# A change to a kernel

A Trainium2 kernel in Tile. Each change is traced through the code before it is run; then its result is given, and at the end why.

## The inputs

From the reference program:

~~~python
D_MODEL = 1024
BATCH = 1
SEQ = 1024
DEPTH = 1
CHUNK = 64
N_META = 16
Q_BLOCK = 128
N_PAD = Q_BLOCK - N_META
PREFIX = N_PAD + N_META
MIX_WIDTH = D_MODEL
RET_HEADS = 4
RET_DV = (MIX_WIDTH // 2) // RET_HEADS
RET_DK = RET_DV // 2
FOX_HEADS = 8
FOX_DH = (MIX_WIDTH // 2) // FOX_HEADS
D_FF = 2816
CONV_W = 3
ROPE_BASE = 10000.0
EPS = 1e-6
NEG = -1e30
RET_QK = RET_HEADS * RET_DK
RET_V = RET_HEADS * RET_DV
FOX_W = FOX_HEADS * FOX_DH
SPLIT_POINTS = (RET_QK, 2 * RET_QK, 2 * RET_QK + RET_V, 2 * RET_QK + 2 * RET_V,
                2 * RET_QK + 2 * RET_V + FOX_W, 2 * RET_QK + 2 * RET_V + 2 * FOX_W,
                2 * RET_QK + 2 * RET_V + 3 * FOX_W)
IN_WIDTH = 2 * RET_QK + 2 * RET_V + 3 * FOX_W + FOX_HEADS
kernel_name = "hymba_retention_fox_convffn_block"
_drawn_inputs = setup_inputs
def setup_inputs(seed: int = 0) -> dict:
    key = jax.random.key(seed)
    ks = jax.random.split(key, 13)
    f32 = jnp.float32
    return {
        "x": jax.random.normal(ks[0], (BATCH, SEQ, D_MODEL), f32),
        "meta_tokens": jax.random.normal(ks[1], (N_META, D_MODEL), f32),
        "attn_norm_g": 1.0 + 0.02 * jax.random.normal(ks[2], (DEPTH, D_MODEL), f32),
        "w_in": jax.random.normal(ks[3], (DEPTH, D_MODEL, IN_WIDTH), f32) * D_MODEL ** -0.5,
        "fox_forget_b": jax.random.uniform(ks[4], (DEPTH, FOX_HEADS), f32, 1.0, 5.0),
        "ret_norm_g": 1.0 + 0.02 * jax.random.normal(ks[5], (DEPTH, RET_V), f32),
        "w_out": jax.random.normal(ks[6], (DEPTH, MIX_WIDTH, D_MODEL), f32) * MIX_WIDTH ** -0.5,
        "ffn_norm_g": 1.0 + 0.02 * jax.random.normal(ks[7], (DEPTH, D_MODEL), f32),
        "w_up": jax.random.normal(ks[8], (DEPTH, D_MODEL, 2 * D_FF), f32) * D_MODEL ** -0.5,
        "conv_w": jax.random.normal(ks[9], (DEPTH, CONV_W, D_FF), f32) * CONV_W ** -0.5,
        "conv_b": 0.02 * jax.random.normal(ks[10], (DEPTH, D_FF), f32),
        "w_down": jax.random.normal(ks[11], (DEPTH, D_FF, D_MODEL), f32) * D_FF ** -0.5,
        "final_norm_g": 1.0 + 0.02 * jax.random.normal(ks[12], (D_MODEL,), f32),
    }
def setup_inputs(seed=0):
    import zlib
    import numpy as np
    out = dict(_drawn_inputs(seed))
    spreads = {}
    factors = {'attn_norm_g': 2.919,
     'ret_norm_g': 6.514,
     'ffn_norm_g': 4.136,
     'conv_b': 6.086,
     'final_norm_g': 2.891}
    for name, (base, spread) in spreads.items():
        noise = np.random.default_rng([zlib.crc32(name.encode()), seed]).standard_normal(out[name].shape)
        drawn = base * np.exp(spread * noise) if base else spread * noise
        out[name] = __import__('jax').numpy.asarray(drawn.astype(out[name].dtype))
    for name, factor in factors.items():
        out[name] = (out[name] * factor).astype(out[name].dtype)
    return out
~~~

## The kernel

This version passes the check below. Parts that the changes do not touch are left out, as marked.

~~~python
from contextlib import ExitStack, nullcontext
import numpy as np
import concourse.bass as bass
import concourse.tile as tile
from concourse import mybir
from concourse.bass import bass_isa
from concourse._compat import with_exitstack
F32 = mybir.dt.float32
F32R = mybir.dt.float32r
AF = mybir.ActivationFunctionType
ALU = mybir.AluOpType
PSUM = bass.MemoryType.PSUM
DRAM = bass.MemoryType.DRAM
P = 128
NM = 16
NF = 1024
NT = NM + NF
Q0 = 14
NQ = NT - Q0
KT = 8
NH_R = 4
NH_F = 8
NFT = 22
EPS = 1e-6
NEG = -1e30
CH_T = [(0, 346), (346, 348), (694, 346)]
CH_Q = [(0, 342), (342, 342), (684, 342)]
TT = [(0, NM)] + [(NM + P * j, P) for j in range(8)]
KTILES = [(P * j, min(P, NT - P * j)) for j in range(9)]
S_AG, S_FG, S_LG, S_RG = 0, 8, 16, 24
S_CW, S_CB, S_FB, S_END = 28, 94, 116, 124
FX = {}
# ... lines 33 to 41 left out
CHUNKS = [(14, 242), (256, 256), (512, 256), (768, 272)]
CW = 272
XG = [0, NM + 256, NM+512, NM+768, NT]
# ... lines 45 to 51 left out
RV = 3
# ... lines 53 to 57 left out
RB = 2
# ... lines 59 to 71 left out
SUME = [255, 0, 0]
OUTE = [127, 8, 66]
@with_exitstack
def tile_hymba_block(ctx, tc, xt, wrv0, wrv1, wft, wout, wup, wdn, small, cst, rope, dtab, out):
    nc = tc.nc
    act, dve, pool, pe, sp = nc.scalar, nc.vector, nc.gpsimd, nc.tensor, nc.sync
    def f(t):
        return t.bitcast(F32)
    def mk(es, name, bufs=1, **kw):
        return es.enter_context(tc.tile_pool(name=name, bufs=bufs, reuse_waits="tile", **kw))
    cp = mk(ctx, "const")
    dr = ctx.enter_context(tc.tile_pool(name="dram", bufs=1, space=DRAM))
    eps_ = ExitStack()
    pj = mk(eps_, "psj", 3, space=PSUM)
    pq = mk(eps_, "psq", 3, space=PSUM)
    pv = mk(eps_, "psv", 2, space=PSUM)
    names = {id(pj): "psj", id(pq): "psq", id(pv): "psv"}
    mix_d = [dr.tile([P, NQ], F32, name=f"mix{k}") for k in range(KT)]
    def bank(pl):
        n = names[id(pl)]
        return pl.tile([P, 512], F32, tag=n, name=n)
    sm = cp.tile([P, S_END], F32, name="sm")
    idf = cp.tile([P, P], F32, name="idf")
# ... lines 95 to 106 stand in the diff
    def rstd(d, n, src, scale, pl):
        pc, fc = (104, 10) if n == NT else (114, 9)
        ps = bank(pl)
        for c in range(fc):
            pe.matmul(ps[:pc, c:c + 1], lhsT=src[:, c::fc], rhs=ones, start=True, stop=True)
        r = cp.tile([P, 10], F32, tag="rst", name="rst", bufs=2)
        act.activation(r[:pc, :fc], ps[:pc, :fc], AF.Sqrt, bias=epsc[:pc], scale=scale)
        dve.reciprocal(r[:pc, :fc], r[:pc, :fc])
        sp.dma_start(d.rearrange("o (p c) -> (o p) c", c=fc), r[:pc, :fc])
    sp_ = mk(ctx, "st", 2)
    wa = ExitStack()
    xp = mk(wa, "xp")
    xh = xp.tile([P, KT, NT], F32R, name="xh")
    xl = xp.tile([P, KT, NT], F32R, name="xl")
    rb = xp.tile([P, NT], F32, name="rb")
    wf = mk(wa, "wf", 2)
    wge = ExitStack()
    wg = mk(wge, "wg", 2)
    def stage(nm, dt=F32):
        return sp_.tile([P, NT], dt, tag="st", name=nm)
    def load_ft(name, eng_lo, after=None):
        off = FX[name]
        hs, ls = [], []
        for half in range(2):
            raw = wf.tile([P, 520], F32, tag="raw", name="f_raw", bufs=RB)[:, :512]
            with tc.issue_after(after.ins) if after is not None else nullcontext():
                sp.dma_start(raw, wft[:, off + half * 512:off + (half + 1) * 512])
            h = wg.tile([P, 4, P], F32R, tag="fh", name="f_hi")
            l = wg.tile([P, 4, P], F32R, tag="fl", name="f_lo")
            split(h, l, raw.rearrange("p (a b) -> p a b", b=P), eng_lo)
            hs.append(h)
            ls.append(l)
        return hs, ls
    def proj_t(unit, chunks, t0):
        hs, ls = unit
        pss = [bank(pj) for _ in chunks]
        for k in range(KT):
            w_h, w_l = hs[k // 4][:, k % 4, :], ls[k // 4][:, k % 4, :]
# ... lines 145 to 149 left out
    def proj_n(wt, k, ps, t0, c0, w):
        w_h, w_l = wt[k]
# ... lines 152 to 155 left out
    def load_rv(p, wr, pool_, k):
        w = RVW[p]
        raw = pool_.tile([P, 520], F32, tag="raw", name="rv_raw", bufs=RV)
        sp.dma_start(raw[:, :w], (wrv0, wrv1)[p][:, k * w:(k + 1) * w])
        h = wr.tile([P, 520], F32R, tag="rh", name="rv_hi", bufs=8)
        l = wr.tile([P, 520], F32R, tag="rl", name="rv_lo", bufs=8)
        split(h[:, :w], l[:, :w], raw[:, :w], (dve if RVE == "dve" or (RVE == "mix" and k % 2) else pool) if p == 0 else (dve, pool)[W1[k]])
        return h, l
    def forget_gates(bb, z):
        n = 9 * NH_F
        zf = z.rearrange("p a b -> p (a b)")
        t1, t2, t3, t4 = [bb.tile([P, n], F32, tag=f"fg{i}", name=f"fg{i}") for i in range(4)]
        dve.scalar_tensor_tensor(t1, zf, -1.0, zf, op0=ALU.mult, op1=ALU.max)
        act.activation(t1, t1, AF.Exp, scale=-1.0)
        dve.tensor_scalar(t2, t1, 1.0, None, op0=ALU.add)
        dve.tensor_scalar(t3, t2, -1.0, None, op0=ALU.add)
        dve.tensor_scalar(t4, t3, 0.0, None, op0=ALU.is_equal)
        act.activation(t2, t2, AF.Ln)
        dve.tensor_tensor(t2, t2, t4, op=ALU.add)
        dve.tensor_tensor(t3, t3, t4, op=ALU.add)
        dve.reciprocal(t3, t3)
        dve.tensor_tensor(t1, t1, t3, op=ALU.mult)
        dve.tensor_tensor(t1, t1, t2, op=ALU.mult)
        dve.tensor_scalar(t2, zf, 0.0, None, op0=ALU.min)
        dve.tensor_tensor(t2, t2, t1, op=ALU.subtract)
        tri = bb.tile([P, 2 * P], F32, tag="tri", name="tri")
        sp.dma_start(tri, cst[:, P:3 * P])
        ps = bank(pq)
        pe.matmul(ps[:, :n], lhsT=tri[:, :P], rhs=t2, start=True, stop=True)
        pe.matmul(ps[:, n:2 * n], lhsT=tri[:, P:], rhs=t2, start=True, stop=True)
        cs = bb.tile([P, n], F32, tag="fg3", name="cs")
        cp_ = bb.tile([P, n], F32, tag="fg1", name="cp")
        dve.tensor_scalar(cs, ps[:, :n], -1.0, None, op0=ALU.mult)
        dve.tensor_copy(cp_, ps[:, n:2 * n])
        for j in range(1, 8):
            c = slice(NH_F * j, NH_F * (j + 1))
# ... lines 192 to 201 stand in the diff
        dts = []
        for s in range(2):
            dt = bk.tile([P, 514], F32, tag="dt", name="dt", bufs=2)
            sp.dma_start(dt, dtab[2 * p + s])
            dts.append(dt)
        rss = [bb.tile([P, P], F32, tag="rs", name="rs", bufs=2) for _ in range(2)]
        r2s = [None, None]
        if p == 0:
            z = bk.tile([P, 9, NH_F], F32, tag="z", name="z")
            pool.memset(z, 200.0)
        ev = [0]
        for b in range(4):
            T0 = NM + 256 * b
            js = ([0] if b == 0 else []) + [2 * b + 1, 2 * b + 2]
            g0, g1 = TT[js[0]][0], T0 + 256
            qs = Q0 if b == 0 else T0
            nq_ = g1 - qs
            nqs, nks, vns = {}, {}, {}
            rj = rts[max(i for i in range(len(rts)) if XT[i] <= js[-1])]
            for j in js:
                t0, r = TT[j]
                tb = bk.tile([P, 384], F32, tag="ropet", name="ropet", bufs=3)
                sp.dma_start(tb[:r], rope[p, :r, j * 384:(j + 1) * 384])
                if ps_first is not None and b == 0:
                    ps = ps_first[0][j]
                else:
                    ps = bank(pj)
                    for k in range(KT):
                        proj_n(wt, k, ps, t0, 0, rw)
                y = bk.tile([P, 4, 2, 32], F32, tag="ry", name="ry", bufs=2)
                act.activation(y[:r].rearrange("p a b c -> p (a b c)"), ps[:r, :256], AF.Copy, scale=rj[:r, j:j + 1])
# ... lines 233 to 254 left out
            for nm in ("ka", "qa", "ql", "kb", "qb"):
                ops[nm] = bk.tile([P, CW], F32R, tag=nm, name=nm, bufs=2)
                def src(j, r):
# ... lines 258 to 261 left out
                for j in js:
                    t0, r = TT[j]
# ... lines 264 to 269 left out
            for j in js:
                t0, r = TT[j]
# ... lines 272 to 284 left out
            for s in range(2):
                h = 2 * p + s
                k2, q2, ql = ops["ka" if s == 0 else "kb"], ops["qa" if s == 0 else "qb"], ops["ql"]
# ... lines 288 to 290 left out
                for (j, q_) in keys:
                    t0, r = TT[j]
# ... lines 293 to 305 left out
                po = bank(pv)
# ... lines 307 to 312 left out
                for i, (j, q_) in enumerate(keys):
                    r = TT[j][1]
                    n = g1 - q_
                    o_ = po[:, q_ - qs:nq_]
# ... lines 317 to 321 left out
                if b < 3:
# ... lines 323 to 328 left out
                    R = rss[s]
                    tmp = bb.tile([P, P], F32, tag="rtmp", name="rtmp", bufs=1)
# ... lines 331 to 344 left out
        def fin():
            for s in range(2):
# ... lines 347 to 349 left out
                if RP[p]:
                    rs_ = bb.tile([P, NQ], F32, tag="rss", name="rss")
                    pool.partition_all_reduce(rs_, sq, P, bass_isa.ReduceOp.add)
                    sp.dma_start(ro_d[h], rs_[0:1, :])
                    r = cp.tile([P, 10], F32, tag="rst", name="rst", bufs=2)
                    ro2 = ro_d[h].rearrange("o (p c) -> (o p) c", c=9)
                    sp.dma_start(r[:114, :9], ro2)
                    act.activation(r[:114, :9], r[:114, :9], AF.Sqrt, bias=epsc[:114], scale=1.0 / P)
                    dve.reciprocal(r[:114, :9], r[:114, :9])
                    sp.dma_start(ro2, r[:114, :9])
                else:
                    rstd(ro_d[h], NQ, sq, 1.0 / P, pv)
                if p == 1:
                    sp.dma_start(mix_d[h], ots[s])
            if p == 0:
                forget_gates(bb, z)
        return fin, ots
    eg = ExitStack()
    gp = mk(eg, "gp", 2, side="right")
    ra = ExitStack()
    wr = mk(ra, "wr")
    bk = mk(ra, "bk")
    sp.dma_start(sm, small)
    pool.memset(ones, 1.0)
    pool.memset(epsc, EPS)
    warm = cp.tile([P, 1], F32, name="warm")
    act.activation(warm, ones, AF.Sqrt)
    xs_ = ExitStack()
    xsp = mk(xs_, "xsp", 3)
    acc = stage("acc")
    XW = max(b - a for a, b in zip(XG, XG[1:]))
    lx = []
    wt0 = []
    zt = xsp.tile([P, 640], F32R, name="zt")
# ... lines 384 to 390 stand in the diff
        c0, c1 = XG[gi], XG[gi + 1]
        n = c1 - c0
        xs = xsp.tile([P, XW], F32, tag="xs", name="xs", bufs=XB)[:, :n]
        lx.append(sp.dma_start(xs, xt[:, k * NT + c0:k * NT + c1]))
        if gi == 0:
            wt0.append(load_rv(0, wr, xsp, k))
        g = sm[:, S_AG + k:S_AG + k + 1]
        act.activation(xh[:, k, c0:c1], xs, AF.Copy, scale=g)
        dve.scalar_tensor_tensor(xl[:, k, c0:c1], xs, g, f(xh)[:, k, c0:c1], op0=ALU.mult, op1=ALU.subtract)
        if k == 0:
            act.activation(acc[:, c0:c1], xs, AF.Square)
        else:
            sq = xsp.tile([P, XW], F32, tag="sqx", name="sq", bufs=2)[:, :n]
            if XS[gi] == 0:
                dve.tensor_tensor(sq, xs, xs, op=ALU.mult)
            elif XS[gi] == 1:
                pool.tensor_tensor(sq, xs, xs, op=ALU.mult)
            else:
                act.activation(sq, xs, AF.Square)
            (dve if XAD[gi] == 0 else pool).tensor_tensor(acc[:, c0:c1], acc[:, c0:c1], sq, op=ALU.add)
    def rt_cols(tiles, dst, c0):
        ps = bank(pv)
        for i, (t0, r) in enumerate(tiles):
            m = min(P, NT - t0)
            pe.matmul(ps[:m, i:i + 1], lhsT=acc[:, t0:t0 + m], rhs=ones, start=True, stop=True)
        n = len(tiles)
        parts = [(P, 0, n)] if tiles[-1][0] + P <= NT else [(P, 0, n - 1), (tiles[-1][1], n - 1, n)]
        for m, i, e in parts:
            r_ = dst[:m, c0 + i:c0 + e]
            act.activation(r_, ps[:m, i:e], AF.Sqrt, bias=epsc[:m], scale=1.0 / 1024)
            dve.reciprocal(r_, r_)
    for k in range(KT):
        load_x(k, 0)
        if k == KT - 1:
            rt_cols(TT[:3], rts[0], 0)
        for j in range(3):
            proj_n(wt0, k, ps_first[0][j], TT[j][0], 0, 264)
        for j in range(3):
            proj_n(wt0, k, ps_first[1][j], TT[j][0], 264, 256)
    for gi in range(1, len(rts)):
        for k in range(KT):
            load_x(k, gi)
        rt_cols(TT[XT[gi]:XT[gi + 1]], rts[gi], XT[gi])
    sp.dma_start(idf, cst[:, 0:P])
    dve.tensor_copy(idr, idf)
    ro_d = [dr.tile([1, NQ], F32, name=f"ro{h}") for h in range(4)]
    def norms():
        for i, r in enumerate(rts):
            dve.tensor_copy(r9[:, XT[i]:XT[i + 1]], r[:, XT[i]:XT[i + 1]])
        rb_d = dr.tile([1, NT], F32, name="rb_d")
        ps = bank(pv)
        pe.transpose(ps[:9, :P], r9, idf)
        act.copy(rT, ps[:9, :P])
# ... lines 444 to 455 stand in the diff
    mixg_d = [dr.tile([P, NQ], F32, name=f"mixg{h}") for h in range(7)]
    def gate(h, gt, o, late=False):
        for ps, (a, n) in zip(proj_t(load_ft(f"rg{h}", (dve, pool)[GL[h]], lx[-1] if h == 0 else None), CH_Q, Q0), CH_Q):
            dve.tensor_tensor(gt[:, a:a + n], ps[:, :n], rb[:, Q0 + a:Q0 + a + n], op=ALU.mult)
        act.activation(gt, gt, AF.Silu)
        if late:
            sp.dma_start(o, ro_d[h].to_broadcast([P, NQ]))
            dve.tensor_tensor(gt, gt, o, op=ALU.mult)
            sp.dma_start(o, mix_d[h])
        dve.scalar_tensor_tensor(gt, gt, sm[:, S_RG + h:S_RG + h + 1], o, op0=ALU.mult, op1=ALU.mult)
        sp.dma_start(mixg_d[h] if late else mix_d[h], gt)
    def scale_rows(k):
        raw, rc = stage("sraw")[:, :NQ], stage("src")[:, :NQ]
        sp.dma_start(raw, mix_d[k])
        sp.dma_start(rc, ro_d[k].to_broadcast([P, NQ]))
        dve.tensor_tensor(raw, raw, rc, op=ALU.mult)
        sp.dma_start(mixg_d[k], raw)
    gate(0, stage("gate")[:, :NQ], ots[0])
# ... lines 474 to 520 stand in the diff
            raws[u] = []
            for hf in range(2):
                raw = wf.tile([P, 520], F32, tag="raw", name="f_raw", bufs=RB)[:, :512]
                sp.dma_start(raw, wft[:, off + hf * 512:off + (hf + 1) * 512])
                raws[u].append(raw)
    def w_split(u):
        if u < len(units_w):
            wts[u] = []
            for raw in raws.pop(u):
                h = wg.tile([P, 4, P], F32R, tag="fh", name="f_hi")
# ... lines 531 to 771 stand in the diff
                ma = mk(so, "ma")
# ... lines 773 to 798 stand in the diff
    pj = mk(ctx, "psj", 3, space=PSUM)
    pq = mk(ctx, "psq", 3, space=PSUM)
    pv = mk(ctx, "psv", 2, space=PSUM)
    names.update({id(pj): "psj", id(pq): "psq", id(pv): "psv"})
    fh = ExitStack()
    hp = mk(fh, "hp", side="right")
    hss = [hp.tile([P, 2, NQ], F32R, name=f"hs{d}") for d in range(KT)]
    wo = mk(so, "wo")
    acc2 = wo.tile([P, NQ], F32, name="acc2")
    for d in range(KT):
        raw = wo.tile([P, 1024], F32, tag="raw", name="wo_raw", bufs=2)
        sp.dma_start(raw, wout[d])
        wh = wo.tile([P, 1024], F32R, tag="uh", name="wo_h", bufs=2)
        wl = wo.tile([P, 1024], F32R, tag="ul", name="wo_l", bufs=2)
        split(wh, wl, raw, pool)
        pss = [bank(pj if d % 2 == 0 else pq) for _ in CH_Q]
        for k in range(KT):
            for i, (w_, hl) in enumerate(((wh, 0), (wh, 1), (wl, 0))):
                for ps, (a, n) in zip(pss, CH_Q):
                    pe.matmul(ps[:, :n], lhsT=w_[:, k * P:(k + 1) * P], rhs=ms[k][hl][:, a:a + n],
                              start=(k == 0 and i == 0), stop=(k == KT - 1 and i == 2))
        for ps, (a, n) in zip(pss, CH_Q):
            dve.tensor_tensor(H[d][:, a:a + n], ps[:, :n], H[d][:, a:a + n], op=ALU.add)
        g = sm[:, S_FG + d:S_FG + d + 1]
        act.activation(hss[d][:, 0, :], H[d], AF.Copy, scale=g)
        dve.scalar_tensor_tensor(hss[d][:, 1, :], H[d], g, f(hss[d])[:, 0, :], op0=ALU.mult, op1=ALU.subtract)
        if d == 0:
            act.activation(acc2, H[d], AF.Square)
        else:
            sq = wo.tile([P, NQ], F32, tag="sq3", name="sq3", bufs=2)
            act.activation(sq, H[d], AF.Square)
            (pool if d < 6 else dve).tensor_tensor(acc2, acc2, sq, op=ALU.add)
# ... lines 831 to 837 left out
    def up(ft):
        hs, ls = [], []
        for half in range(2):
            raw = wu.tile([P, 1024], F32, tag="raw", name="u_raw", bufs=1)
# ... lines 842 to 856 left out
        at = fw.tile([P, NQ], F32, tag="at", name="at")
        for ps, (a, n) in zip(pa, CH_Q):
# ... lines 859 to 864 left out
        act.activation(ca, ca, AF.Silu, bias=sm[:, S_CB + ft:S_CB + ft + 1])
# ... lines 866 to 869 left out
        for ps, (a, n) in zip(pb, chb):
# ... lines 871 to 881 left out
    def down(sts, c0, n, d):
        ps = bank(pq)
        for i, (u, wh, wl) in enumerate(sts):
            w_h, w_l = wh[:, d * P:(d + 1) * P], wl[:, d * P:(d + 1) * P]
# ... lines 886 to 890 left out
    prev = []
# ... lines 892 to 900 left out
    on = es.tile([P, P], F32, name="on", bufs=1)
# ... lines 902 to 921 left out
    for ci, (c0, n) in enumerate(FCH):
        ac = es.tile([P, 512], F32, tag="ac", name="ac3")[:, :n]
        for d in range(KT):
# ... lines 925 to 928 left out
            else:
                sq = es.tile([P, 512], F32, tag="sq4", name="sq4", bufs=4)[:, :n]
                act.activation(sq, hsl, AF.Square)
                last = (pool if SUME[ci] & (1 << d) else dve).tensor_tensor(ac, ac, sq, op=ALU.add)
        ps = bank(pj)
# ... lines 934 to 939 left out
        pr = bank(pv)[:, :n]
# ... lines 941 to 945 left out
        if ci in (0, len(FCH) - 1):
# ... lines 947 to 964 left out
        for j, (t0, r) in enumerate(TT):
# ... lines 966 to 972 left out
        same = (k // 64) == (q // 64)
# ... lines 974 to 982 left out
def _pack(inputs):
# ... lines 984 to 991 left out
    base = {"rg": 1024, "fq": 1536, "fk": 2048, "fv": 2560}
# ... lines 993 to 997 left out
    sm = np.concatenate([v(a["attn_norm_g"][0]), v(a["ffn_norm_g"][0]), v(a["final_norm_g"]), v(a["ret_norm_g"][0])]
# ... lines 999 to 1016 left out
~~~

## The check

Each version is built for the chip and then run in the instruction-level simulator with its race detector on. The run must end, and the outputs must be finite and agree with the reference within bounds. A version can fail by a data race, a semaphore race, a deadlock, NaN or inf, wrong values, a read of memory that it has not written, or a refusal by the build. The simulator fills memory that was never written with NaN and refuses most reads of bytes that still belong to an earlier tile. Tile gives a tile its slot at its first write; tiles of one tag take their slots in the order in which the code first writes them, while other ready work may be reordered; a deadlock over slots is found when the kernel is built.

## Change 1, to the kernel above

~~~diff
--- before.py
+++ after.py
@@ -95,12 +95,10 @@
     idr = cp.tile([P, P], F32R, name="idr")
     ones = cp.tile([P, 1], F32, name="ones")
     epsc = cp.tile([P, 1], F32, name="epsc")
-    c_d = dr.tile([9, NH_F * P], F32, name="c_d")
+    c_d = dr.tile([3, 9 * NH_F * P], F32, name="c_d")
     rts = [cp.tile([P, 9], F32, name=f"rts{i}") for i in range(len(XG) - 1)]
-    rtk = cp.tile([P, 9], F32, name="rtk")
     r9 = cp.tile([P, 9], F32, name="r9")
     rT = cp.tile([9, P], F32, name="rT")
-    rT2 = cp.tile([9, P], F32, name="rT2")
     def split(hi, lo, src, eng_lo):
         act.copy(hi, src)
         eng_lo.tensor_tensor(lo, src, f(hi), op=ALU.subtract)
@@ -192,10 +190,15 @@
             dve.tensor_tensor(cp_[:, c], cp_[:, c], cp_[:, NH_F * (j - 1):NH_F * j], op=ALU.add)
         dve.tensor_tensor(cs[:, NH_F:], cs[:, NH_F:], cp_[:, :n - NH_F], op=ALU.subtract)
         pst = bank(pq)
-        pe.transpose(pst[:n, :P], cs, idf)
-        ct = bb.tile([P, 2 * P], F32, tag="tri", name="ct")[:n, :P]
-        act.copy(ct, pst[:n, :P])
-        sp.dma_start(c_d.rearrange("j (h p) -> (j h) p", p=P), ct)
+        ct = bb.tile([P, 2 * P], F32, tag="tri", name="ct")
+        for i in range(3):
+            c_ = bb.tile([P, n], F32R, tag="fg0", name="cpc")
+            dve.tensor_copy(c_, cs)
+            if i < 2:
+                dve.tensor_tensor(cs, cs, f(c_), op=ALU.subtract)
+            pe.transpose(pst[:n, :P], f(c_), idf)
+            act.copy(ct[:n, :P], pst[:n, :P])
+            sp.dma_start(c_d[i:i + 1, :].rearrange("o (r p) -> (o r) p", p=P), ct[:n, :P])
     def retention(p, wt, ps_first):
         rw = RVW[p] - 256
         ots = [gp.tile([P, NQ], F32, tag="g", name="ot") for _ in range(2)]
@@ -384,7 +387,6 @@
     pool.memset(f(zt), 0.0)
     for _ in range(WARM):
         pe.matmul(bank(pv), lhsT=zt[:, 0:P], rhs=zt[:, P:], start=True, stop=True)
-    pool.memset(rT2, 0.0)
     pool.memset(r9, 0.0)
     ps_first = ([bank(pj) for _ in range(3)], [bank(pq) for _ in range(3)])
     def load_x(k, gi):
@@ -444,12 +446,6 @@
         sp.dma_start(rb_d[:, 0:NM], rT[0:1, 0:NM])
         sp.dma_start(rb_d[:, NM:].rearrange("o (j p) -> (o j) p", p=P), rT[1:9, :])
         sp.dma_start(rb, rb_d.to_broadcast([P, NT]))
-        sp.dma_start(rT2[0:8, :], rb_d[:, 0:NF].rearrange("o (j p) -> (o j) p", p=P))
-        sp.dma_start(rT2[8:9, 0:NM], rb_d[:, NF:])
-    def norms_k():
-        ps = bank(pv)
-        pe.transpose(ps[:, :9], rT2, idf[:9, :9])
-        act.copy(rtk, ps[:, :9])
     xs_.close()
     bb = mk(ra, "bb")
     fin, ots = retention(0, wt0, ps_first)
@@ -474,47 +470,51 @@
     fin()
     wt1 = [load_rv(1, wr, bb, k) for k in range(KT)]
     gate(1, stage("gate")[:, :NQ], ots[1])
-    norms_k()
     retention(1, wt1, None)[0]()
     for k in range(2):
         scale_rows(k)
-    for h in (2, 3):
-        gt, o = [gp.tile([P, NQ], F32, tag="g", name=n) for n in ("gate", "aux")]
-        gate(h, gt, o, True)
     ra.close()
     wge.close()
     eg.close()
     eps_.close()
     ef = ExitStack()
-    pS, pT, pO, pj = (mk(ef, n, 2, space=PSUM) for n in ("psS", "psT", "psO", "psD"))
+    pS = mk(ef, "psS", 3, space=PSUM)
+    pO, pj = (mk(ef, n, 2, space=PSUM) for n in ("psO", "psD"))
+    pT = mk(ef, "psT", 1, space=PSUM)
     names.update({id(pS): "psS", id(pT): "psT", id(pO): "psO", id(pj): "psD"})
     fa = ExitStack()
     fp = mk(fa, "fp", 1, side="right")
     wg = mk(wa, "wx", 4)
-    NS = 1152
-    qrs = [fp.tile([P, P], F32R, name=f"qr{i}") for i in range(4)]
-    for t in qrs:
-        pool.memset(f(t), 0.0)
+    HS = (slice(0, 64), slice(64, P))
     m7 = []
-    mtri = fp.tile([P, P], F32R, name="mtri")
-    mrem = fp.tile([P, NM], F32R, name="mrem")
+    msk = fp.tile([P, P], F32R, name="msk")
     mk_ = stage("mk")
-    mb_ = mk_[:, P + NM:P + 2 * NM]
-    pool.memset(mk_[:, 0:P + 2 * NM], 0.0)
-    pool.affine_select(mk_[:, 0:P], mk_[:, 0:P], pattern=[[-1, P]], compare_op=ALU.is_ge, fill=NEG, base=0,
-                       channel_multiplier=1)
-    pool.affine_select(mk_[:, P:P + NM], mk_[:, P:P + NM], pattern=[[-1, NM]], compare_op=ALU.is_ge, fill=NEG, base=0,
-                       channel_multiplier=1)
-    pool.affine_select(mb_, mb_, pattern=[[-1, NM]], compare_op=ALU.is_ge, fill=NEG, base=-NM, channel_multiplier=1)
-    pool.affine_select(mb_, mb_, pattern=[[0, NM]], compare_op=ALU.is_ge, fill=0.0, base=-NM, channel_multiplier=1)
-    dve.tensor_tensor(mrem, mk_[:, P:P + NM], mb_, op=ALU.add)
-    dve.tensor_copy(mtri, mk_[:, 0:P])
-    class Pair:
-        pass
-    pairs = [Pair() for _ in range(4)]
-    units_w = [f"{n}{p}" for p in range(4) for n in ("fq", "fk", "fv")]
-    raws = {}
-    wts = {}
+    pool.memset(mk_[:, :P], 0.0)
+    pool.affine_select(mk_[:, :P], mk_[:, :P], pattern=[[1, P]], compare_op=ALU.is_ge, fill=NEG, base=0,
+                       channel_multiplier=-1)
+    dve.tensor_copy(msk, mk_[:, :P])
+    k1, kB, q1, qB, qm = [[fp.tile([P, NT], F32R, name=f"{n}{s}") for s in range(2)]
+                          for n in ("k1", "kB", "q1", "qB", "qm")]
+    one3 = fp.tile([3, NT], F32, name="one3")
+    pool.memset(one3, 1.0)
+    for s in range(2):
+        o = 64 - 64 * s
+        pool.memset(f(kB[s])[o:o + 32], 1.0)
+        pool.memset(f(kB[s])[o + 32:o + 64], 0.0)
+        for t in (qB[s], qm[s]):
+            pool.memset(f(t)[o:o + 64], 0.0)
+            sp.dma_start(f(t)[o:o + 3], one3)
+    vaH = [fp.tile([P, 9, 3, 64], F32R, name=f"vaH{i}") for i in range(2)]
+    vaL = [fp.tile([P, 9, 3, 64], F32R, name=f"vaL{i}") for i in range(2)]
+    for i in range(2):
+        pool.memset(f(vaH[i])[:, :, 1, :], 1.0)
+        pool.memset(f(vaL[i])[:, :, 1, :], 0.0)
+    mxs = [fp.tile([P, 9, 3], F32, name=f"mx{i}") for i in range(2)]
+    for t in mxs:
+        pool.memset(t, NEG)
+    md = [dr.tile([2, 9 * P], F32, name=f"md{i}") for i in range(2)]
+    units_w = ["fq0", "fk0", "fv0", "fq1", "fk1", "fv1", "rg2", "fq2", "fk2", "fv2", "rg3", "fq3", "fk3", "fv3"]
+    raws, wts, qst, kst = {}, {}, {}, {}
     def w_dma(u):
         if u < len(units_w):
             off = FX[units_w[u]]
@@ -531,241 +531,230 @@
                 l = wg.tile([P, 4, P], F32R, tag="fl", name="f_lo")
                 split(h, l, raw.rearrange("p (a b) -> p a b", b=P), dve)
                 wts[u].append((h, l))
-    def q_half(pr, s):
-        h_, o_ = (slice(0, 64), slice(64, P)) if s == 0 else (slice(64, P), slice(0, 64))
-        qh = fp.tile([P, NT], F32R, tag="q2h", name="q2h", bufs=3)
-        ql = fp.tile([P, NT], F32R, tag="q2l", name="q2l", bufs=3)
-        act.copy(qh[h_], pr.qst[h_])
-        dve.tensor_tensor(ql[h_], pr.qst[h_], f(qh)[h_], op=ALU.subtract)
-        sp.dma_start(f(qh)[o_], f(qh)[h_])
-        sp.dma_start(f(ql)[o_], f(ql)[h_])
-        pr.q[s] = (qh, ql)
-    def k_half(pr, s):
-        h_, o_ = (slice(0, 64), slice(64, P)) if s == 0 else (slice(64, P), slice(0, 64))
-        k2 = fp.tile([P, NT], F32R, tag="k2", name="k2", bufs=3)
-        act.copy(k2[h_], pr.kst[h_])
-        dve.tensor_tensor(k2[o_], pr.kst[h_], f(k2)[h_], op=ALU.subtract)
-        pr.k[s] = k2
-    def dense(hooks):
-        w_dma(0)
-        w_split(0)
-        u = 0
-        for p in range(4):
-            pr = pairs[p]
-            pr.q, pr.k = [None, None], [None, None]
-            for nm in ("q", "k"):
-                w_dma(u + 1)
-                st = stage(f"{nm}st")
-                for ci, (a, n) in enumerate(CH_T):
-                    ps = bank(pj)
-                    for k in range(KT):
-                        w_h, w_l = (t[:, k % 4, :] for t in wts[u][k // 4])
-                        for i, (w_, x_) in enumerate(((w_h, xh), (w_h, xl), (w_l, xh))):
-                            pe.matmul(ps[:, :n], lhsT=w_, rhs=x_[:, k, a:a + n],
-                                      start=(k == 0 and i == 0), stop=(k == KT - 1 and i == 2))
-                            yield 5
-                    if nm == "q":
-                        dve.scalar_tensor_tensor(st[:, a:a + n], ps[:, :n], 0.125, rb[:, a:a + n],
-                                                 op0=ALU.mult, op1=ALU.mult)
-                    else:
-                        dve.tensor_tensor(st[:, a:a + n], ps[:, :n], rb[:, a:a + n], op=ALU.mult)
-                    if ci == 0:
-                        w_split(u + 1)
-                if nm == "q":
-                    pr.qst = st
-                    q_half(pr, 0)
-                    if p == 0 or free[p - 1]:
-                        q_half(pr, 1)
-                    else:
-                        hooks.append(lambda pr=pr: q_half(pr, 1))
+    def v_tiles(vst, p):
+        for g0 in (0, 4, 8):
+            js = range(g0, min(9, g0 + 4))
+            r = KTILES[g0][1]
+            T = bank(pT)
+            for j in js:
+                pe.transpose(T[:r, (j - g0) * P:(j - g0 + 1) * P], vst[:, P * j:P * j + r], idf)
+            src = T[:r, :len(js) * P].rearrange("p (j s e) -> p j s e", s=2, e=64)
+            hi, lo = vaH[p % 2][:r, g0:g0 + len(js), 0::2, :], vaL[p % 2][:r, g0:g0 + len(js), 0::2, :]
+            act.copy(hi, src)
+            dve.tensor_tensor(lo, src, f(hi), op=ALU.subtract)
+    def gate_tail(h, gt):
+        act.activation(gt, gt, AF.Silu)
+        o = stage("aux")[:, :NQ]
+        sp.dma_start(o, ro_d[h].to_broadcast([P, NQ]))
+        dve.tensor_tensor(gt, gt, o, op=ALU.mult)
+        sp.dma_start(o, mix_d[h])
+        dve.scalar_tensor_tensor(gt, gt, sm[:, S_RG + h:S_RG + h + 1], o, op0=ALU.mult, op1=ALU.mult)
+        sp.dma_start(mixg_d[h], gt)
+    def dense():
+        for u, nm in enumerate(units_w):
+            kind, i_ = nm[:2], int(nm[2])
+            w_dma(u + 1)
+            chunks = CH_Q if kind in ("fq", "rg") else CH_T
+            t0 = Q0 if kind in ("fq", "rg") else 0
+            if kind in ("fq", "fk"):
+                st = fp.tile([P, NT], F32, tag=kind, name=kind)
+                (qst if kind == "fq" else kst)[i_] = st
+            else:
+                st = stage("vst" if kind == "fv" else "gate")
+                st = st[:, :NQ] if kind == "rg" else st
+            for ci, (a, n) in enumerate(chunks):
+                ps = bank(pj)
+                for k in range(KT):
+                    w_h, w_l = (t[:, k % 4, :] for t in wts[u][k // 4])
+                    for i, (w_, x_) in enumerate(((w_h, xh), (w_h, xl), (w_l, xh))):
+                        pe.matmul(ps[:, :n], lhsT=w_, rhs=x_[:, k, t0 + a:t0 + a + n],
+                                  start=(k == 0 and i == 0), stop=(k == KT - 1 and i == 2))
+                        yield 160
+                rbs = rb[:, t0 + a:t0 + a + n]
+                if kind == "fq":
+                    dve.scalar_tensor_tensor(st[:, t0 + a:t0 + a + n], ps[:, :n], 0.125, rbs, op0=ALU.mult, op1=ALU.mult)
                 else:
-                    pr.kst = st
-                    k_half(pr, 0)
-                    if p == 0 or free[p - 1]:
-                        k_half(pr, 1)
-                    else:
-                        hooks.append(lambda pr=pr: k_half(pr, 1))
-                u += 1
-            w_dma(u + 1)
-            va = fp.tile([P, 9, 2, P], F32R, tag="va", name="va", bufs=2)
-            pool.memset(f(va)[:, 8, :, :], 0.0)
-            for g0 in (0, 4, 8):
-                ps = bank(pj)
-                js = range(g0, min(9, g0 + 4))
-                for j in js:
-                    t0, r = KTILES[j]
-                    c = (j - g0) * P
-                    for k in range(KT):
-                        w_h, w_l = (t[:, k % 4, :] for t in wts[u][k // 4])
-                        for i, (w_, x_) in enumerate(((w_h, xh), (w_l, xh), (w_h, xl))):
-                            pe.matmul(ps[:r, c:c + P], lhsT=x_[:, k, t0:t0 + r], rhs=w_,
-                                      start=(k == 0 and i == 0), stop=(k == KT - 1 and i == 2))
-                            yield 2
-                for j in js:
-                    r = KTILES[j][1]
-                    c = (j - g0) * P
-                    sc = rtk[:r, j:j + 1]
-                    for s in range(2):
-                        v = ps[:r, c + 64 * s:c + 64 * s + 64]
-                        hi = va[:r, j, s, 64 * s:64 * s + 64]
-                        act.activation(hi, v, AF.Copy, scale=sc)
-                        dve.scalar_tensor_tensor(va[:r, j, s, 64 - 64 * s:P - 64 * s], v, sc, f(hi),
-                                                 op0=ALU.mult, op1=ALU.subtract)
-                if g0 == 0:
+                    dve.tensor_tensor(st[:, a:a + n], ps[:, :n], rbs, op=ALU.mult)
+                if ci == 0:
                     w_split(u + 1)
-            pr.v = va
-            u += 1
-    ORDER = (7, 0, 6, 1, 5, 2, 4, 3)
-    units = []
-    for p in range(4):
-        units += [(p, 0, j) for j in ORDER] + [(p, 0, 8)] + [(p, 1, j) for j in ORDER]
-    st_ = {}
-    def bias_rows(d, n, h):
-        sp.dma_start(d[:, 0:NM], c_d[0:1, h * P:h * P + NM].to_broadcast([n, NM]))
-        sp.dma_start(d[:, NM:].rearrange("p (j c) -> p j c", c=P),
-                     c_d[1:9, h * P:(h + 1) * P].unsqueeze(0).to_broadcast([n, 8, P]))
-    def load_bias(p, s):
-        pr = pairs[p]
-        if s == 0:
-            pr.b = [None, None]
-            pr.br = fp.tile([P, NT], F32, tag="br", name="br")
-            for i in range(2):
-                bias_rows(pr.br[16 * i:16 * i + 16], 16, 2 * p + i)
-        pr.b[s] = fp.tile([P, NT], F32, tag="bias", name="bias", bufs=2)
-        bias_rows(pr.b[s], P, 2 * p + s)
-    def blocks(w):
-        return [(a, min(512, w - a)) for a in range(0, w, 512)]
-    def part_a(u):
-        p, s, j = u
-        pr = pairs[p]
-        rem = j == 8
-        R, w = (32, NT) if rem else (P, P * (j + 1))
-        S = fp.tile([P, NS], F32, tag="S", name="S", bufs=3)
-        if rem:
-            for i in range(2):
-                for hl in range(2):
-                    pool.tensor_copy(qrs[2 * i + hl][:, 16 * i:16 * i + 16], f(pr.q[i][hl])[:, NF:NT])
-            pool.memset(S[0:32, NT:], 0.0)
-        nm = fp.tile([P, 4], F32, tag="nm", name="nm", bufs=6)
-        bs = blocks(w)
-        prev = 3.0e38
-        for bi, (a, n) in enumerate(bs):
+            if kind == "fv":
+                v_tiles(st, i_)
+                yield 1100
+            elif kind == "rg":
+                gate_tail(i_, st)
+    def prep_k(h):
+        p, s = divmod(h, 2)
+        h_, o_ = HS[s], HS[1 - s]
+        act.copy(kB[s][h_], kst[p][h_])
+        dve.tensor_tensor(k1[s][o_], kst[p][h_], f(kB[s])[h_], op=ALU.subtract)
+        sp.dma_start(f(k1[s])[h_], f(kB[s])[h_])
+        o = 64 - 64 * s
+        cd = c_d.rearrange("i (j h p) -> i j h p", h=NH_F, p=P)
+        sp.dma_start(f(kB[s])[o:o + 3, 0:NM], cd[:, 0, h, 0:NM])
+        sp.dma_start(f(kB[s])[o:o + 3, NM:].rearrange("i (j p) -> i j p", p=P), cd[:, 1:9, h, :])
+    def prep_q(h):
+        p, s = divmod(h, 2)
+        h_, o_ = HS[s], HS[1 - s]
+        c = slice(Q0, NT)
+        act.copy(q1[s][h_, c], qst[p][h_, c])
+        sp.dma_start(f(qm[s])[h_, c], f(q1[s])[h_, c])
+        dve.tensor_tensor(qB[s][h_, c], qst[p][h_, c], f(q1[s])[h_, c], op=ALU.subtract)
+        sp.dma_start(f(q1[s])[o_, c], f(q1[s])[h_, c])
+    def max_step(h, j):
+        s = h % 2
+        t0, R = KTILES[j]
+        q_ = Q0 if j == 0 else 0
+        w = min(NT, P * j + P)
+        for ci, a in enumerate(range(0, w, 512)):
+            n = min(512, w - a)
+            last = a + n == w
             ps = bank(pS)
-            last = bi == len(bs) - 1
-            if rem:
-                seq = [(qrs[2 * i + hl], pr.k[i][:, a:a + n]) for i in range(2) for hl in range(2)]
+            pe.matmul(ps[:R - q_, :n], lhsT=qm[s][:, t0 + q_:t0 + R], rhs=kB[s][:, a:a + n], start=True, stop=not last)
+            if last:
+                pe.matmul(ps[:R - q_, n - R:n], lhsT=msk[:, q_:R], rhs=idr[:, :R], start=False, stop=True)
+            dve.tensor_reduce(mxs[s][:R - q_, j, ci:ci + 1], ps[:R - q_, :n], axis=mybir.AxisListType.X, op=ALU.max)
+    def max_end(h):
+        s = h % 2
+        mf = fp.tile([P, 9], F32, tag="mf", name="mf", bufs=2)
+        dve.tensor_reduce(mf, mxs[s], axis=mybir.AxisListType.X, op=ALU.max)
+        m2 = fp.tile([P, 2, 9], F32R, tag="m2", name="m2", bufs=2)
+        dve.tensor_scalar(m2[:, 0, :], mf, -1.0, None, op0=ALU.mult)
+        dve.scalar_tensor_tensor(m2[:, 1, :], mf, -1.0, f(m2)[:, 0, :], op0=ALU.mult, op1=ALU.subtract)
+        return m2
+    def max_rows(h, m2):
+        s = h % 2
+        T = bank(pT)
+        pe.transpose(T[:18, :P], f(m2).rearrange("p a b -> p (a b)"), idf)
+        mr = fp.tile([18, P], F32, tag="mr", name="mr", bufs=2)
+        act.copy(mr, T[:18, :P])
+        sp.dma_start(md[s].rearrange("i (j p) -> (i j) p", p=P), mr)
+        o = 64 - 64 * s + 3
+        sp.dma_start(f(qB[s])[o:o + 2, Q0:P], md[s][:, 0:P - Q0])
+        sp.dma_start(f(qB[s])[o:o + 2, P:NT], md[s][:, P:NT])
+    def head_units(h):
+        us = []
+        for ci, (qs, qn) in enumerate(CHUNKS):
+            cur, w = [], 0
+            for i, (t0, r) in enumerate(KTILES):
+                if t0 >= qs + qn:
+                    break
+                q0 = max(qs, t0)
+                n = qs + qn - q0
+                if w + n > 512:
+                    us.append((h, ci, cur))
+                    cur, w = [], 0
+                cur.append((i, q0, n, w))
+                w += n
+            us.append((h, ci, cur))
+        return us
+    units = [u for h in range(NH_F) for u in head_units(h)]
+    NU = len(units) // NH_F
+    pt, po_ = {}, {}
+    def part_s(t):
+        h, ci, parts = units[t]
+        s = h % 2
+        ps = bank(pS)
+        P2 = fp.tile([P, 2, 512], F32R, tag="P2", name="P2", bufs=5)
+        spans = []
+        for (i, q0, n, off) in parts:
+            t0, r = KTILES[i]
+            diag = q0 < t0 + r
+            for e, (k_, q_) in enumerate(((k1, q1), (kB, qB))):
+                pe.matmul(ps[:r, off:off + n], lhsT=k_[s][:, t0:t0 + r], rhs=q_[s][:, q0:q0 + n],
+                          start=(e == 0), stop=(e == 1 and not diag))
+            if diag:
+                m = t0 + r - q0
+                pe.matmul(ps[:r, off:off + m], lhsT=idr[:, :r], rhs=msk[:, q0 - t0:r], start=False, stop=True)
+            if spans and spans[-1][0] == r:
+                spans[-1][2] = off + n
             else:
-                seq = [(pr.q[s][hl][:, P * j:P * j + P], pr.k[s][:, a:a + n]) for hl in range(2)]
-            for i, (l_, r_) in enumerate(seq):
-                pe.matmul(ps[:, :n], lhsT=l_, rhs=r_, start=(i == 0), stop=(not last and i == len(seq) - 1))
-            if last:
-                m_ = n if rem else P
-                pe.matmul(ps[:, n - m_:n], lhsT=idr, rhs=mrem if rem else mtri, start=False, stop=True)
-            bias = pr.br if rem else pr.b[s]
-            dve.tensor_tensor_reduce(out=S[:R, a:a + n], in0=ps[:R, :n], in1=bias[:R, a:a + n], scale=-1.0,
-                                     scalar=prev, op0=ALU.add, op1=ALU.min, accum_out=nm[:R, bi:bi + 1])
-            prev = nm[:R, bi:bi + 1]
-        sm_ = fp.tile([P, 2], F32, tag="sums", name="sums", bufs=4)
-        act.activation(S[:R, :w], S[:R, :w], AF.Exp, scale=-1.0, bias=prev, accum_out=sm_[:R, 0:1])
-        st_[u] = (S, sm_, R, w)
-    def part_n(u):
-        S, sm_, R, w = st_[u]
-        dve.reciprocal(sm_[:R, 1:2], sm_[:R, 0:1])
-        pool.tensor_scalar(S[:R, :w], S[:R, :w], sm_[:R, 1:2], 1.0, op0=ALU.mult, op1=ALU.mult)
-    def part_b(u):
-        p, s, j = u
-        S, sm_, R, w = st_[u]
-        pts = []
-        n_p = 9 if j == 8 else j + 1
-        per = 9 if j == 8 else 4
-        for g0 in range(0, n_p, per):
-            ii = range(g0, min(n_p, g0 + per))
-            T = bank(pT)
-            for i in ii:
-                pe.transpose(T[:, (i - g0) * R:(i - g0 + 1) * R], S[:R, P * i:P * i + P], idf[:R, :R])
-            n = len(ii) * R
-            ph = fp.tile([P, 512], F32R, tag="ph", name="ph", bufs=3)
-            pl = fp.tile([P, 512], F32R, tag="pl", name="pl", bufs=3)
-            act.copy(ph[:, :n], T[:, :n])
-            dve.tensor_tensor(pl[:, :n], T[:, :n], f(ph)[:, :n], op=ALU.subtract)
-            pts += [(ph[:, (i - g0) * R:(i - g0 + 1) * R], pl[:, (i - g0) * R:(i - g0 + 1) * R]) for i in ii]
-        st_[u] = pts
-    obank = {}
-    def collect(p, s, ps, c0, n, o0):
-        pr = pairs[p]
-        h_, x_ = (slice(0, 64), slice(64, P)) if s == 0 else (slice(64, P), slice(0, 64))
-        if not hasattr(pr, "o"):
-            pr.o = fp.tile([P, NQ], F32, tag="o", name="o")
-            pr.n = 0
-        tmp = fp.tile([P, 512], F32, tag="otmp", name="otmp", bufs=2)
-        act.copy(tmp[h_, :n], ps[x_, c0:c0 + n])
-        dve.tensor_tensor(pr.o[h_, o0:o0 + n], ps[h_, c0:c0 + n], tmp[h_, :n], op=ALU.add)
-        pr.n += n
+                spans.append([r, off, off + n])
+        for r, a, b in spans:
+            act.activation(f(P2)[:r, 1, a:b], ps[:r, a:b], AF.Exp)
+        for r, a, b in spans:
+            act.copy(P2[:r, 0, a:b], f(P2)[:r, 1, a:b])
+        pt[t] = (P2, spans)
+    def part_d(t):
+        P2, spans = pt[t]
+        for r, a, b in spans:
+            dve.tensor_tensor(P2[:r, 1, a:b], f(P2)[:r, 1, a:b], f(P2)[:r, 0, a:b], op=ALU.subtract)
+    o_t = {}
+    def part_v(t):
+        h, ci, parts = units[t]
+        p, s = divmod(h, 2)
+        qs, qn = CHUNKS[ci]
+        P2, _ = pt.pop(t)
+        last_u = t + 1 == len(units) or units[t + 1][:2] != (h, ci)
+        if (h, ci) not in po_:
+            po_[h, ci] = bank(pO)
+        po = po_[h, ci]
+        for x, (i, q0, n, off) in enumerate(parts):
+            r = KTILES[i][1]
+            vH = vaH[p % 2][:r, i, s:s + 2, :].rearrange("p a b -> p (a b)")
+            vL = vaL[p % 2][:r, i, s:s + 2, :].rearrange("p a b -> p (a b)")
+            fin = last_u and x == len(parts) - 1
+            for e, (v_, P_) in enumerate(((vH, 0), (vH, 1), (vL, 0))):
+                pe.matmul(po[:, q0 - qs:qn], lhsT=v_, rhs=P2[:r, P_, off:off + n],
+                          start=(i == 0 and e == 0), stop=(fin and e == 2))
+        if not last_u:
+            return
+        h_, o_ = HS[s], HS[1 - s]
+        if p not in o_t:
+            o_t[p] = fp.tile([P, NQ], F32, tag="o", name="o")
+        o = o_t[p]
+        c = slice(qs - Q0, qs - Q0 + qn)
+        dve.reciprocal(o[h_, c], po[o_, :qn])
+        dve.tensor_tensor(o[h_, c], po[h_, :qn], o[h_, c], op=ALU.mult)
         if p == 3:
-            act.copy(m7[0][h_, o0:o0 + n], pr.o[h_, o0:o0 + n])
-            dve.tensor_tensor(m7[1][h_, o0:o0 + n], pr.o[h_, o0:o0 + n], f(m7[0])[h_, o0:o0 + n], op=ALU.subtract)
-        elif pr.n == 2 * NQ:
-            sp.dma_start(mixg_d[4 + p], pr.o)
-    def part_c(u):
-        p, s, j = u
-        pr = pairs[p]
-        pts = st_.pop(u)
-        if j == 8:
-            ps = bank(pO)
-            for ss in range(2):
-                for i, hl in enumerate(pts):
-                    for e, t in enumerate(hl):
-                        pe.matmul(ps[:, 16 * ss:16 * ss + 16], lhsT=pr.v[:, i, ss, :], rhs=t[:, 16 * ss:16 * ss + 16],
-                                  start=(i == 0 and e == 0), stop=(i == 8 and e == 1))
-            for ss in range(2):
-                collect(p, ss, ps, 16 * ss, 16, NF - Q0)
-            return
-        g = j // 4
-        if (p, s, g) not in obank:
-            obank[p, s, g] = [bank(pO), 0]
-        ob = obank[p, s, g]
-        ps = ob[0]
-        c = (j % 4) * P
-        for i, hl in enumerate(pts):
-            for e, t in enumerate(hl):
-                pe.matmul(ps[:, c:c + P], lhsT=pr.v[:, i, s, :], rhs=t,
-                          start=(i == 0 and e == 0), stop=(i == j and e == 1))
-        ob[1] += 1
-        if ob[1] == 4:
-            q0 = Q0 if g == 0 else 0
-            collect(p, s, ps, q0, 512 - q0, 512 * g + q0 - Q0)
+            act.copy(m7[0][h_, c], o[h_, c])
+            dve.tensor_tensor(m7[1][h_, c], o[h_, c], f(m7[0])[h_, c], op=ALU.subtract)
+        elif s == 1 and ci == 3:
+            sp.dma_start(mixg_d[4 + p], o)
     def load_m(k, m):
         raw = f(m)[:, 1, :]
         sp.dma_start(raw, mixg_d[k])
-        split(m[:, 0, :], m[:, 1, :], raw, dve)
+        split(m[:, 0, :], m[:, 1, :], raw, pool)
         ms.append((m[:, 0, :], m[:, 1, :]))
     ms = []
     ENG = {mybir.EngineType.PE, mybir.EngineType.DVE, mybir.EngineType.Activation, mybir.EngineType.Pool}
-    PERIOD = 17
-    hooks = []
-    free = [False] * 4
-    dn = dense(hooks)
-    NDENSE = KT * 3 * (5 * 6 + 2 * 9)
+    LAG = 3
     so = ExitStack()
+    dn = dense()
+    done = [0]
+    def run(upto):
+        while done[0] < upto:
+            c = next(dn, 0)
+            if c == 0:
+                done[0] = 1 << 60
+            done[0] += c
+    U = KT * 9 * 160
+    V = U + 1100
+    GOAL = [2 * U + V + 5 * U // 8, 4 * U + V, 4 * U + 2 * V + 3 * U // 4, 7 * U + 2 * V, 7 * U + 3 * V + 3 * U // 4,
+            10 * U + 3 * V, 1 << 50]
+    SPLIT = (3, 3, 4, 4, 5, 6, 7, 8, 9)
     with tc.manual_schedule(engines=ENG):
-        done = 0
-        def run(n):
-            nonlocal done
-            end = done + n
-            while done < end:
-                c = next(dn, 0)
-                if c == 0:
-                    return
-                done += c
-        load_bias(0, 0)
-        run(NDENSE)
-        for t in range(len(units) + 3):
-            p, at = divmod(t, PERIOD)
-            if p < 3:
-                want = NDENSE + p * NDENSE + (at + 1) * NDENSE // PERIOD
-                run((want - done) // 2)
-            elif p == 3 and at == 0:
-                run(1 << 30)
+        w_dma(0)
+        w_split(0)
+        run(2 * U)
+        prep_k(0)
+        prep_q(0)
+        for j in range(9):
+            run(2 * U + V * (j + 2) // 12)
+            max_step(0, j)
+        run(2 * U + V * 11 // 12)
+        m2 = max_end(0)
+        run(2 * U + V)
+        max_rows(0, m2)
+        run(GOAL[0])
+        for t in range(len(units) + LAG):
+            h, at = divmod(t, NU)
+            if h < 6:
+                want = GOAL[h] + (GOAL[h + 1] - GOAL[h]) * (at + 1) // NU if h < 5 else (
+                    GOAL[5] + V * (at + 1) // NU)
+                mid = (done[0] + want) // 2
+                run(mid)
+            elif h == 6 and at == 0:
+                run(1 << 50)
                 wa.close()
                 hl_ = mk(ctx, "hl")
                 H = [hl_.tile([P, NQ], F32, name=f"H{d}") for d in range(KT)]
@@ -773,26 +762,28 @@
                 m7 += [stage("m7h", F32R)[:, :NQ], stage("m7l", F32R)[:, :NQ]]
                 for d in range(KT):
                     sp.dma_start(H[d], xt[:, d * NT + Q0:(d + 1) * NT])
-            if p == 3 and at in (3, 5, 7, 9, 11, 13, 15):
+            if h in (6, 7) and at in (2, 5, 8, 11) and len(ms) < 7:
                 load_m(len(ms), ma.tile([P, 2, NQ], F32R, tag="m", name="m_sp", bufs=7))
-            if 0 <= t - 2 < len(units):
-                part_b(units[t - 2])
             if t < len(units):
-                part_a(units[t])
-                if at == 0:
-                    load_bias(p, 1)
-                if at == 8:
-                    free[p] = True
-                    while hooks:
-                        hooks.pop(0)()
-                if at == 12 and p < 3:
-                    load_bias(p + 1, 0)
-            if p < 3:
-                run(want - done)
+                part_s(t)
+                if h < 7:
+                    if at == 0:
+                        prep_k(h + 1)
+                    if at == 1:
+                        prep_q(h + 1)
+                    for j in range(9):
+                        if SPLIT[j] == at:
+                            max_step(h + 1, j)
+                    if at == SPLIT[8]:
+                        m2 = max_end(h + 1)
+                    if at == SPLIT[8] + 1:
+                        max_rows(h + 1, m2)
             if 0 <= t - 1 < len(units):
-                part_n(units[t - 1])
-            if t - 3 >= 0:
-                part_c(units[t - 3])
+                part_d(t - 1)
+            if h < 6:
+                run(want)
+            if t - LAG >= 0:
+                part_v(t - LAG)
     ms.append(m7)
     fa.close()
     ef.close()
~~~

### Trace

1. The diff in order.
- `c_d` becomes [3, 9216]; `rtk` and `rT2` go.
- `forget_gates`: three F32R pieces on tag `fg0`, one `ct` on tag `tri`, three DMAs into `c_d`.
- The `rT2` memset, the `rT2` DMAs, `norms_k` and the late `gate` calls for heads 2 and 3 go.
- PSUM becomes `psS` 3, `psO` 2, `psD` 2, `psT` 1.
- `fp` (one buffer by default) gets `msk`, five pairs of [P, NT] operands, `vaH`/`vaL`, `mxs`; DRAM gets `md`. `units_w` has 14 units.
- Functions: `v_tiles`, `gate_tail`, a new `dense`, `prep_k`, `prep_q`, the max functions, `part_s/d/v`.
- The driver gets `run(upto)`, `GOAL` and the loop over `units`; `load_m` splits on pool.

2. Forget pieces. Does reusing `fg0` lose `t1`? Its last read is `dve.tensor_tensor(t2, t2, t1, op=ALU.subtract)`, long before the first `cpc`. `ct` replaces `tri` after both matmuls. `cs` is [P, (j h)], so the transposed row order is (j h), which matches `"i (j h p) -> i j h p"`. The three pieces sum to `cs`. This closes.

3. PSUM: 3 + 2 + 2 + 1 = 8 banks, the number a partition has. `T` in `v_tiles` takes up to 4*128 = 512 columns, and `T[:18, :P]` fits too.

4. Mask. `pattern=[[1, P]]`, multiplier -1: entry (p, c) is kept at 0 for c >= p, else NEG. `part_s` multiplies by `idr[:, :r]`, giving msk[key, query]. `max_step` uses `msk` as lhsT, giving out[q, k] = msk[k, q]. For j = 8, R = 16, the last chunk has n = 16, so `n - R` is 0. Both orientations are causal.

5. Operand algebra, s = 0, o = 64. `k1` holds k-hi on rows 0-63 and k-lo on 64-127; `q1` holds q-hi twice. `kB` holds k-hi, then three c rows at 64-66, ones to row 95, zeros after. `qB` holds q-lo, ones at 64-66, then -max hi/lo at 67-68. The sum is khi·qhi + klo·qhi + khi·qlo + c - max, as wanted. In `qm` rows 67 onward are zero, so the maximum sees only c. For j = 0 the `mxs` row 0 is query 14, and `md[:, 0:114]` goes to columns 14-127. Spare rows hold NEG, whose split stays finite. Arithmetic is sound.

6. Values. The slot `vaH[..., s:s+2, :]` is [V0 | 1] for s = 0 and [1 | V1] for s = 1, so `po[h_]` is the numerator and `po[o_]` the sum. `vaL` has 0 in the middle. `reciprocal` reads one PSUM input and `tensor_tensor` only one PSUM input. Legal.

7. Space. Per partition, `fp`: ten operands 41600, `one3` 4160, `msk` 512, `va` 27648, `fq`+`fk` 8320, `P2` 20480, `o` 4104, small tiles about 1700 (`mr` 1024, `m2` 288, `mxs` 216, `mf` 72): about 108500. `xp` 70720, `wf` 4160, `wx` 16384, `st` 8320, printed constants about 2500. The total is near 210600, against 208 KiB = 212992, the usable figure the Trainium skill's SBUF page gives. Close, but the printed tiles fit.

8. Count the dense work. Each chunk yields 8*3 = 24 times 160; three chunks give 72*160 = 11520 = `KT * 9 * 160` = U. A value unit yields 1100 more, V. So fq0 ends at U, fk0 at 2U, fv0 at 2U + V, fq1 at 3U + V.

9. Does `run(2 * U)` finish fk0? `while done[0] < upto` stops after the 144th `next`, where the generator is suspended on the `yield 160` after the last matmul of fk0's third chunk. The line after it, `dve.tensor_tensor(st[:, a:a + n], ps[:, :n], rbs, op=ALU.mult)` with a = 694, n = 346, has not been issued. The next call is `prep_k(0)`, with `act.copy(kB[s][h_], kst[p][h_])` over all 1040 columns. Columns 694-1039 of `kst[0]` are thus read, in code order, before their only write. That is an unwritten read in the simulator. For later heads `run(mid)` precedes `prep_k`, so the generator has moved past its pause; only the first head is hit.

10. Slots of `fq`. `st = fp.tile([P, NT], F32, tag=kind, name=kind)` gives no `bufs`, and `fp = mk(fa, "fp", 1, side="right")`, so there is one slot. fq0 is read by `prep_q(0)` and `prep_q(1)` (p = 0 for both heads). When is fq1 first written? `GOAL[0] = 2 * U + V + 5 * U // 8` is 7200 beyond fv0, 45 matmuls into fq1. Its first chunk ends at 24, so by the 25th step the DVE evacuation `dve.scalar_tensor_tensor(st[:, t0 + a:t0 + a + n], ...)` has been issued. This happens in `run(GOAL[0])`, before the loop over t.

11. When is `prep_q(1)` issued? In the loop, at h = 0, `at == 1`, after `part_s(1)`. It contains `act.copy(q1[s][h_, c], qst[p][h_, c])` and the DVE subtract into `qB`, both reading fq0. So fq0 cannot be released until those run, while fq1's first write needs that slot. The block is `with tc.manual_schedule(engines=ENG)`, and ENG includes DVE and Activation, so code order holds on them. The DVE evacuation of fq1 waits for the release, and the release waits for a DVE instruction further down the same stream. Nothing else frees the slot.

12. Do later pairs have it? NU: the chunks give 1 + 2 + 3 + 7 = 13 units. fq2 is first evacuated near 5U + 2V + U/3. In head 2 progress starts at 4U + 2V + 3U/4 and reaches that around at = 3, after `prep_q(3)` at at = 1. fk1 is evacuated in the loop after GOAL[0] + 3U/8 + U/3, while `prep_k(1)` is at t = 0: the mid run at t = 0 covers only about half of (GOAL[1] - GOAL[0])/13, so it is clear. The fault belongs to fq1 alone.

13. Remaining rotations. `P2` has 5 buffers for a lag of 3; `psO` holds one bank per (h, ci) in order; four `fh`/`fl` buffers hold two units, and `w_split(u + 1)` runs after chunk 0 of u. `st` has two: gate and aux. No further cycle appears.

14. Weighing. The trace found two faults: the slot cycle over tag `fq`, found at build, and the early read of `kst[0]`, met only in simulation. The cycle comes first. It rests on the manual order holding on DVE. The forecast is that the build reports a deadlock.

Verdict before the run: it deadlocks (chance of passing: 4 in 100).

### Result

The version deadlocked.

~~~text
DeadlockException: Deadlock detected!
Tile f_raw_3496 (needed by I-3497, InstDMACopy from kernel.py::524) is waiting for a slot of tag 'raw' of pool 'wf' (bufs=2); all of that tag's slots are held by f_raw_3349, f_raw_3351.
Tile fq_3353 (needed by I-3379, InstTensorScalarPtr from kernel.py::575) is waiting for a slot of tag 'fq' (without tag= or offset=, a tile's tag is its name) of pool 'fp' (bufs=1); all of that tag's slots are held by fq_2987.
Tile psD_3414 (needed by I-3415, InstMatmult from kernel.py::570) is waiting for a slot of tag 'psD' (without tag= or offset=, a tile's tag is its name) of pool 'psD' (bufs=2); all of that tag's slots are held by psD_3354, psD_3388.
If the tiles on a line above must be live at the same time, raise bufs= for their tag or give some of them another tag.
  line 1003, in kernel: with tile.TileContext(nc, schedule_with_timeline_sim=True) as tc:
~~~

## Why change 1 failed

Another version passed the same check. Against the failing version:

~~~diff
--- before.py
+++ after.py
@@ -654,7 +654,8 @@
         h, ci, parts = units[t]
         s = h % 2
         ps = bank(pS)
-        P2 = fp.tile([P, 2, 512], F32R, tag="P2", name="P2", bufs=5)
+        pf = fp.tile([P, 512], F32, tag="pf", name="pf", bufs=3)
+        P2 = fp.tile([P, 2, 512], F32R, tag="P2", name="P2", bufs=4)
         spans = []
         for (i, q0, n, off) in parts:
             t0, r = KTILES[i]
@@ -670,20 +671,20 @@
             else:
                 spans.append([r, off, off + n])
         for r, a, b in spans:
-            act.activation(f(P2)[:r, 1, a:b], ps[:r, a:b], AF.Exp)
+            act.activation(pf[:r, a:b], ps[:r, a:b], AF.Exp)
         for r, a, b in spans:
-            act.copy(P2[:r, 0, a:b], f(P2)[:r, 1, a:b])
-        pt[t] = (P2, spans)
+            act.copy(P2[:r, 0, a:b], pf[:r, a:b])
+        pt[t] = (P2, pf, spans)
     def part_d(t):
-        P2, spans = pt[t]
+        P2, pf, spans = pt[t]
         for r, a, b in spans:
-            dve.tensor_tensor(P2[:r, 1, a:b], f(P2)[:r, 1, a:b], f(P2)[:r, 0, a:b], op=ALU.subtract)
+            dve.tensor_tensor(P2[:r, 1, a:b], pf[:r, a:b], f(P2)[:r, 0, a:b], op=ALU.subtract)
     o_t = {}
     def part_v(t):
         h, ci, parts = units[t]
         p, s = divmod(h, 2)
         qs, qn = CHUNKS[ci]
-        P2, _ = pt.pop(t)
+        P2 = pt.pop(t)[0]
         last_u = t + 1 == len(units) or units[t + 1][:2] != (h, ci)
         if (h, ci) not in po_:
             po_[h, ci] = bank(pO)
@@ -729,13 +730,13 @@
             done[0] += c
     U = KT * 9 * 160
     V = U + 1100
-    GOAL = [2 * U + V + 5 * U // 8, 4 * U + V, 4 * U + 2 * V + 3 * U // 4, 7 * U + 2 * V, 7 * U + 3 * V + 3 * U // 4,
-            10 * U + 3 * V, 1 << 50]
+    GOAL = [2 * U + V + 5 * U // 8, 4 * U + V + 1, 4 * U + 2 * V + 3 * U // 4, 7 * U + 2 * V + 1, 7 * U + 3 * V + 3 * U // 4,
+            10 * U + 3 * V + 1, 1 << 50]
     SPLIT = (3, 3, 4, 4, 5, 6, 7, 8, 9)
     with tc.manual_schedule(engines=ENG):
         w_dma(0)
         w_split(0)
-        run(2 * U)
+        run(2 * U + 1)
         prep_k(0)
         prep_q(0)
         for j in range(9):
@@ -743,7 +744,9 @@
             max_step(0, j)
         run(2 * U + V * 11 // 12)
         m2 = max_end(0)
-        run(2 * U + V)
+        prep_k(1)
+        prep_q(1)
+        run(2 * U + V + 1)
         max_rows(0, m2)
         run(GOAL[0])
         for t in range(len(units) + LAG):
@@ -767,9 +770,9 @@
             if t < len(units):
                 part_s(t)
                 if h < 7:
-                    if at == 0:
+                    if at == 0 and h > 0:
                         prep_k(h + 1)
-                    if at == 1:
+                    if at == 1 and h > 0:
                         prep_q(h + 1)
                     for j in range(9):
                         if SPLIT[j] == at:
~~~

The deciding rule comes from the code and the message: `fq` has one slot, and `tc.manual_schedule(engines=ENG)` lists DVE and Activation. That it fixes their code order is inferred, and the message fits it. `fp = mk(fa, "fp", 1, side="right")` and `st = fp.tile([P, NT], F32, tag=kind, name=kind)` give `fq` that slot.

`run(GOAL[0])` drives dense work to `2 * U + V + 5 * U // 8`, 45 matmuls into fq1. Chunk 0 takes 24, so its evacuation `dve.scalar_tensor_tensor(st[:, t0 + a:t0 + a + n], ...)`, fq1's first write, is issued there. `prep_q(1)`, the last reader of fq0, comes only inside the loop at `at == 1`. Its DVE subtract stands behind the evacuation, which waits for fq0's slot. The message names this: `fq_3353` waits, `fq_2987` holds. The `psD` and `raw` lines likely follow: fq1's third chunk needs a third `psD` bank, and `w_split` stands after the blocked evacuation.

The repair issues `prep_k(1)` and `prep_q(1)` before `run(GOAL[0])` and skips them in the loop for head 0 (`h > 0`). Fq0's last reader now precedes fq1's first write, which is a cure.

On a chip. The build stops while the instructions are being ordered, so no program exists and nothing reaches a chip.

The trace in hindsight. Steps 10 and 11 decided it: the one `fq` slot, and the reader queued after the writer on DVE. The message confirms the pair, and so settles the doubt in step 14 about manual order. Step 7 is false in "`m2` 288": 2*9*4 bytes in two buffers is 144; the total near 210600 still holds within a few hundred bytes. Step 13's "No further cycle appears" is consistent with the `psD` and `raw` lines if those are consequences. Step 9's unwritten read of columns 694-1039 of `kst[0]` was not run; the passing version removes it with `run(2 * U + 1)`, which resumes the generator past the last evacuation.

To carry over. When a generator's progress is interleaved with consumers under a manual schedule, check for each single-slot tag that the last reader of the old tile is issued before the first write of the new one.
